# Building the residual weights of two up-projection halves per tile with an accumulating DMA instead of a VectorE subtraction

A Trainium2 kernel in raw Bass, reviewed for correctness before it was run.

## The reference

~~~python
import jax, jax.numpy as jnp
from jax import lax
import numpy as np
D_MODEL = 2048
BATCH = 1
SEQ = 256
DEPTH = 1
CHUNK = 64
D_HGRN = D_MODEL // 2
HGRN_HEAD_DIM = 128
HGRN_HEADS = D_HGRN // HGRN_HEAD_DIM
D_POOL = D_MODEL - D_HGRN
POOL_WINDOWS = (2, 4, 8, 16)
N_POOL_GROUPS = len(POOL_WINDOWS)
POOL_GROUP_DIM = D_POOL // N_POOL_GROUPS
D_IN = 4 * D_HGRN + D_POOL
D_FF = 5632
RMS_EPS = 1e-6
kernel_name = "hymba_style_hgrn2_pool_macaron_block"
def rmsnorm(x, gain):
    x32 = x.astype(jnp.float32)
    y = x32 * lax.rsqrt(jnp.mean(x32 * x32, axis=-1, keepdims=True) + RMS_EPS)
    return (y * gain.astype(jnp.float32)).astype(x.dtype)
def swiglu(h, w_gate, w_up, w_down):
    return (jax.nn.silu(h @ w_gate) * (h @ w_up)) @ w_down
def hgrn2_mixer(q, f_logit, i, g, lb, g_norm):
    b_sz, t_len, _ = q.shape
    n_chunks = t_len // CHUNK
    f = lb.astype(jnp.float32) + (1.0 - lb.astype(jnp.float32)) * jax.nn.sigmoid(f_logit.astype(jnp.float32))
    log_f = jnp.log(f)
    k = 1.0 - f
    def to_chunks(a):
        a = a.astype(jnp.float32).reshape(b_sz, n_chunks, CHUNK, HGRN_HEADS, HGRN_HEAD_DIM)
        return a.transpose(1, 0, 3, 2, 4)
    qs, ks, vs, gs = to_chunks(q), to_chunks(k), to_chunks(i), to_chunks(log_f)
    causal = jnp.tril(jnp.ones((CHUNK, CHUNK), dtype=bool))
    def step(state, xs):
        qc, kc, vc, gc = xs
        cum = jnp.cumsum(gc, axis=2)
        diff = cum[:, :, :, None, :] - cum[:, :, None, :, :]
        decay = jnp.exp(jnp.where(causal[None, None, :, :, None], diff, -jnp.inf))
        scores = jnp.einsum('bhtd,bhsd,bhtsd->bhts', qc, kc, decay)
        o_intra = jnp.einsum('bhts,bhsv->bhtv', scores, vc)
        o_inter = jnp.einsum('bhtk,bhkv->bhtv', qc * jnp.exp(cum), state)
        last = cum[:, :, -1:, :]
        new_state = jnp.exp(last[:, :, 0, :])[..., None] * state + jnp.einsum(
            'bhsk,bhsv->bhkv', kc * jnp.exp(last - cum), vc)
        return new_state, o_intra + o_inter
    state0 = jnp.zeros((b_sz, HGRN_HEADS, HGRN_HEAD_DIM, HGRN_HEAD_DIM), jnp.float32)
    _, o = lax.scan(step, state0, (qs, ks, vs, gs))
    o = o.transpose(1, 0, 3, 2, 4).reshape(b_sz, t_len, HGRN_HEADS, HGRN_HEAD_DIM)
    o = rmsnorm(o, g_norm).reshape(b_sz, t_len, D_HGRN)
    return (o * jax.nn.silu(g.astype(jnp.float32))).astype(q.dtype)
def pool_mixer(u, w_pool, pool_scale):
    t_len = u.shape[1]
    u32 = u.astype(jnp.float32)
    pos = jnp.arange(t_len, dtype=jnp.int32)
    outs = []
    for gi, w in enumerate(POOL_WINDOWS):
        seg = u32[..., gi * POOL_GROUP_DIM:(gi + 1) * POOL_GROUP_DIM]
        csum = jnp.cumsum(seg, axis=1)
        csum_prev = jnp.pad(csum, ((0, 0), (w, 0), (0, 0)))[:, :t_len]
        count = jnp.minimum(pos + 1, w).astype(jnp.float32)[None, :, None]
        pooled = (csum - csum_prev) / count - seg
        outs.append(jnp.einsum('btc,cd->btd', pooled, w_pool[gi].astype(jnp.float32)))
    y = jnp.concatenate(outs, axis=-1) * pool_scale.astype(jnp.float32)
    return y.astype(u.dtype)
def setup_inputs(seed: int = 0) -> dict:
    key = jax.random.key(seed)
    ks = jax.random.split(key, 20)
    n = jax.random.normal
    def gain(k, d):
        return 1.0 + 0.02 * n(k, (DEPTH, d), jnp.float32)
    return {
        "x": n(ks[0], (BATCH, SEQ, D_MODEL), jnp.float32),
        "ffn1_pre_g": gain(ks[1], D_MODEL),
        "ffn1_w_gate": n(ks[2], (DEPTH, D_MODEL, D_FF), jnp.float32) * D_MODEL ** -0.5,
        "ffn1_w_up": n(ks[3], (DEPTH, D_MODEL, D_FF), jnp.float32) * D_MODEL ** -0.5,
        "ffn1_w_down": n(ks[4], (DEPTH, D_FF, D_MODEL), jnp.float32) * D_FF ** -0.5,
        "ffn1_post_g": gain(ks[5], D_MODEL),
        "mix_pre_g": gain(ks[6], D_MODEL),
        "w_in": n(ks[7], (DEPTH, D_MODEL, D_IN), jnp.float32) * D_MODEL ** -0.5,
        "hgrn_lb_logits": n(ks[8], (DEPTH + 1, D_HGRN), jnp.float32),
        "hgrn_g_norm": gain(ks[9], HGRN_HEAD_DIM),
        "w_pool": n(ks[10], (DEPTH, N_POOL_GROUPS, POOL_GROUP_DIM, POOL_GROUP_DIM), jnp.float32) * POOL_GROUP_DIM ** -0.5,
        "pool_scale": gain(ks[11], D_POOL),
        "w_out": n(ks[12], (DEPTH, D_MODEL, D_MODEL), jnp.float32) * D_MODEL ** -0.5,
        "mix_post_g": gain(ks[13], D_MODEL),
        "ffn2_pre_g": gain(ks[14], D_MODEL),
        "ffn2_w_gate": n(ks[15], (DEPTH, D_MODEL, D_FF), jnp.float32) * D_MODEL ** -0.5,
        "ffn2_w_up": n(ks[16], (DEPTH, D_MODEL, D_FF), jnp.float32) * D_MODEL ** -0.5,
        "ffn2_w_down": n(ks[17], (DEPTH, D_FF, D_MODEL), jnp.float32) * D_FF ** -0.5,
        "ffn2_post_g": gain(ks[18], D_MODEL),
    }
def reference(x, ffn1_pre_g, ffn1_w_gate, ffn1_w_up, ffn1_w_down, ffn1_post_g,
              mix_pre_g, w_in, hgrn_lb_logits, hgrn_g_norm, w_pool, pool_scale,
              w_out, mix_post_g, ffn2_pre_g, ffn2_w_gate, ffn2_w_up, ffn2_w_down,
              ffn2_post_g):
    lb_all = jnp.cumsum(jax.nn.softmax(hgrn_lb_logits.astype(jnp.float32), axis=0), axis=0)
    split_at = [D_HGRN, 2 * D_HGRN, 3 * D_HGRN, 4 * D_HGRN]
    for l in range(DEPTH):
        h = swiglu(rmsnorm(x, ffn1_pre_g[l]), ffn1_w_gate[l], ffn1_w_up[l], ffn1_w_down[l])
        x = x + 0.5 * rmsnorm(h, ffn1_post_g[l])
        h = rmsnorm(x, mix_pre_g[l])
        proj = h @ w_in[l]
        q, f_logit, i, g, u = jnp.split(proj, split_at, axis=-1)
        y_rec = hgrn2_mixer(q, f_logit, i, g, lb_all[l], hgrn_g_norm[l])
        y_pool = pool_mixer(u, w_pool[l], pool_scale[l])
        y = jnp.concatenate([y_rec, y_pool], axis=-1) @ w_out[l]
        x = x + rmsnorm(y, mix_post_g[l])
        h = swiglu(rmsnorm(x, ffn2_pre_g[l]), ffn2_w_gate[l], ffn2_w_up[l], ffn2_w_down[l])
        x = x + 0.5 * rmsnorm(h, ffn2_post_g[l])
    return x
_drawn_inputs = setup_inputs
def setup_inputs(seed=0):
    import zlib
    import numpy as np
    out = dict(_drawn_inputs(seed))
    spreads = {}
    factors = {'ffn1_pre_g': 3.28,
     'ffn1_post_g': 4.731,
     'hgrn_g_norm': 24.148,
     'pool_scale': 18.369,
     'mix_post_g': 10.977,
     'ffn2_pre_g': 18.521,
     'ffn2_post_g': 35.168}
    for name, (base, spread) in spreads.items():
        noise = np.random.default_rng([zlib.crc32(name.encode()), seed]).standard_normal(out[name].shape)
        drawn = base * np.exp(spread * noise) if base else spread * noise
        out[name] = __import__('jax').numpy.asarray(drawn.astype(out[name].dtype))
    for name, factor in factors.items():
        out[name] = (out[name] * factor).astype(out[name].dtype)
    return out
~~~

## The kernel before

This version passed the check below.

Parts that the change does not touch are left out, as marked.

~~~python
import concourse.bass as bass
from concourse import mybir
from concourse.alu_op_type import AluOpType as ALU
from contextlib import ExitStack
P = 128
SEQ, D, FF = 256, 2048, 5632
TOK = SEQ // P
KC = D // P
FC = FF // P
NT = 512
FTILES = FF // NT
DN = D // NT
DH = D // 2
HEADS = DH // P
INTILES = 5 * DH // NT
WINDOWS = (2, 4, 8, 16)
WMAX = max(WINDOWS)
EPS = 1e-6
LEVELS = (1, 2, 4, 8, 16, 32, 64)
RAW = 4
RING = 4
AHEAD = RING - 1
U1 = 0
D1 = U1 + 16 * FTILES
IN = D1 + 2 * FC
OUT = IN + 8 * INTILES
U2 = OUT + 2 * KC
D2 = U2 + 16 * FTILES
END = D2 + 2 * FC
G_FFN1, G_MIX, G_FFN2, LB0, LB1, PSC = 0, 16, 32, 48, 56, 64
VROWS = 72
VEARLY = G_MIX
TB = (4, 5, 6)
JUNK = 7
def build(nc, x_d, g1pre_d, w1g_d, w1u_d, w1d_d, g1post_d, mixpre_d, win_d, lb_d, gnorm_d,
          wpool_d, psc_d, wout_d, mixpost_d, g2pre_d, w2g_d, w2u_d, w2d_d, g2post_d, out_d):
    f32 = mybir.dt.float32
    f32r = mybir.dt.float32r
    i32 = mybir.dt.int32
    ACT = mybir.ActivationFunctionType
    AX = mybir.AxisListType
    K = 1024
    base = (nc.sbuf_base + 63) // 64 * 64
    def at(name, kib, shape, dt=f32):
        return nc.alloc_sbuf_tensor_at(name, shape, dt, offset=base + int(kib * K))
    raw = at("raw", 0, [P, RAW, 2048])
    whi = at("whi", 32, [P, RING, 1024], f32r)
    wlo = at("wlo", 48, [P, RING, 1024], f32r)
    hT_hi = at("hT_hi", 64, [P, FC, SEQ], f32r)
    hT_lo = at("hT_lo", 108, [P, FC, SEQ], f32r)
    xT_hi = at("xT_hi", 152, [P, KC, SEQ], f32r)
    xT_lo = at("xT_lo", 168, [P, KC, SEQ], f32r)
    x = at("x", 184, [P, TOK, D])
    nat = at("nat", 200, [P, TOK, NT])
    ident = at("ident", 204, [P, P])
    vrow = at("vrow", 204.5, [P, P])
    vcol = at("vcol", 205, [P, VROWS])
    ss = at("ss", 205.5, [P, 6, TOK, DN])
    ms = at("ms", 205.75, [P, 6, TOK])
    rr = at("rr", 205.875, [P, 6, TOK])
    mhalf = at("mhalf", 206, [P, TOK * HEADS])
    lbt = at("lbt", 206.125, [P, 6, HEADS])
    hss = at("hss", 206.375, [P, TOK, HEADS])
    hms = at("hms", 206.5, [P, TOK, HEADS])
    hrr = at("hrr", 206.625, [P, TOK, HEADS])
    yg = at("yg", 152, [P, DN, TOK, NT])
    gpost = at("gpost", 168, [P, D])
    yT_hi = hT_hi
    yT_lo = hT_lo
    vrest = at("vrest", 64, [P, P])
    T = at("T", 64, [P, HEADS, SEQ])
    pooledT = at("pooledT", 64, [P, HEADS, SEQ])
    u_sb = at("u_sb", 72, [P, TOK, DH])
    qP = at("qP", 80, [P, HEADS, SEQ])
    osq = at("osq", 80, [P, TOK, DH])
    kR = at("kR", 88, [P, HEADS, SEQ])
    orn = at("orn", 88, [P, TOK, DH])
    v_sb = at("v_sb", 96, [P, TOK, DH])
    mask = at("mask", 104, [P, len(LEVELS), P])
    wp_sb = at("wp_sb", 108, [P, 8, 256])
    S = at("S", 124, [P, HEADS, 3 * P])
    sg = at("sg", 136, [P, TOK, DH])
    band = at("band", 144, [P, len(WINDOWS), SEQ + P])
    gn_sb = at("gn_sb", 150.5, [P, P])
    with ExitStack() as ctx:
        ps = [ctx.enter_context(nc.psum_tensor(f"ps{i}", [P, NT], f32)) for i in range(8)]
        def sem(name):
            return ctx.enter_context(nc.semaphore(name))
        raw_in = [sem(f"raw_in{i}") for i in range(RAW)]
        hi_ready, lo_ready = sem("hi_ready"), sem("lo_ready")
        w_used = sem("w_used")
        x_in = [sem(f"x_in{i}") for i in range(DN)]
        vec_in, vrest_in, gain_in, mixw_in = sem("vec_in"), sem("vrest_in"), sem("gain_in"), sem("mixw_in")
        ident_ok, consts_ok = sem("ident_ok"), sem("consts_ok")
        vcol_tr, vcol_ok = sem("vcol_tr"), sem("vcol_ok")
        silu_ok, h_ok = sem("silu_ok"), sem("h_ok")
        h_tr, h_hi, h_lo = sem("h_tr"), sem("h_hi"), sem("h_lo")
        y_done, y_free, y_sq = sem("y_done"), sem("y_free"), sem("y_sq")
        ms_ok, r_ok = sem("ms_ok"), sem("r_ok")
        xn_ok, x_sq = sem("xn_ok"), sem("x_sq")
        x_tr, x_hi, x_lo = sem("x_tr"), sem("x_hi"), sem("x_lo")
        dv, gp = sem("dv"), sem("gp")
        nat_ok, in_tr, in_ev, fk_ok = sem("nat_ok"), sem("in_tr"), sem("in_ev"), sem("fk_ok")
        lb_in, lb_exp = sem("lb_in"), sem("lb_exp")
        lev_ready, lev_done, s_last = sem("lev_ready"), sem("lev_done"), sem("s_last")
        o_done, o_sq, hms_ok, hr_ok, orn_ok = (sem(n) for n in ("o_done", "o_sq", "hms_ok", "hr_ok", "orn_ok"))
        pool_mm, pool_ev, wp_mm, yp_hi, yp_lo = (sem(n) for n in ("pool_mm", "pool_ev", "wp_mm", "yp_hi", "yp_lo"))
        yrec_ok, yr_tr, yr_hi, yr_lo = (sem(n) for n in ("yrec_ok", "yr_tr", "yr_hi", "yr_lo"))
        out_ok = sem("out_ok")
        block = ctx.enter_context(nc.Block())
        in_cols = [DH + NT * t for t in range(2)] + [NT * t for t in range(2)] + \
                  [2 * DH + NT * t for t in range(2)] + [4 * DH + NT * t for t in range(2)] + \
                  [3 * DH + NT * t for t in range(2)]
        out_kc = list(range(KC // 2, KC)) + list(range(KC // 2))
        def flat(ap):
            return ap.rearrange("p a b -> p (a b)")
        @block.sync
        def _(sp):
            def load(first_half, src, chunks, j=0):
                n = first_half // 2
                if not (isinstance(j, int) and first_half + 16 * j < 2 * RAW):
                    sp.wait_ge(lo_ready, j * 16 + (first_half - 2 * RAW + 2))
                dst = raw[:, n % RAW, :].rearrange("p (c f) -> p c f", c=chunks)
                sp.dma_start(dst, src).then_inc(raw_in[n % RAW], 16)
            def up_tile(b, j, wg, wu):
                for m, w in enumerate((wg, wu)):
                    rows = w[0].rearrange("(c p) f -> p c f", p=P)
                    for q in range(4):
                        if b == U1 and isinstance(j, int) and m == 0 and q:
                            load_x(q)
                        load(b + 8 * m + 2 * q, rows[:, 4 * q:4 * q + 4, bass.ds(j * NT, NT)], 4, j)
            def up(b, wg, wu):
                up_tile(b, 0, wg, wu)
                with sp.Fori(1, FTILES) as j:
                    up_tile(b, j, wg, wu)
            def down(b, w, order):
                rows = w[0].rearrange("(c p) n -> p c n", p=P)
                for i in range(2):
                    for n in range(0, len(order), 2):
                        load(b + len(order) * i + n, rows[:, order[n]:order[n] + 2, 1024 * i:1024 * (i + 1)], 2)
            xv = x_d[0].rearrange("(t p) d -> p t d", p=P)
            def load_x(n):
                cols = slice(n * NT, (n + 1) * NT)
                sp.dma_start(x[:, :, cols], xv[:, :, cols]).then_inc(x_in[n], 16)
            sp.dma_start(vrow[0:VEARLY, :], g1pre_d.rearrange("a (c p) -> (a c) p", p=P)).then_inc(vec_in, 16)
            load_x(0)
            up_tile(U1, 0, w1g_d, w1u_d)
            with sp.Fori(1, FTILES) as j:
                up_tile(U1, j, w1g_d, w1u_d)
            down(D1, w1d_d, list(range(FC)))
            rows = win_d[0].rearrange("(c p) f -> p c f", p=P)
            for t in range(INTILES):
                for q in range(4):
                    load(IN + 8 * t + 2 * q, rows[:, 4 * q:4 * q + 4, in_cols[t]:in_cols[t] + NT], 4)
            down(OUT, wout_d, out_kc)
            up(U2, w2g_d, w2u_d)
            down(D2, w2d_d, list(range(FC)))
            ov = out_d[0].rearrange("(t p) d -> p t d", p=P)
            for n in range(DN):
                sp.wait_ge(xn_ok, TOK * DN * 2 + TOK * (n + 1))
                sp.dma_start(ov[:, :, n * NT:(n + 1) * NT], x[:, :, n * NT:(n + 1) * NT]).then_inc(out_ok, 16)
            sp.wait_ge(out_ok, 16 * DN)
        @block.gpsimd
        def _(pool):
            count = [0]
            def link(ins):
                count[0] += 1
                ins.then_inc(gp, 1)
                pool.wait_ge(gp, count[0])
            link(nc.gpsimd.memset(ident[:], 0.0))
            nc.gpsimd.affine_select(out=ident[:], in_=ident[:], compare_op=ALU.not_equal, fill=1.0, base=0,
                                    pattern=[[-1, P]], channel_multiplier=1).then_inc(ident_ok, 1)
            link(nc.gpsimd.memset(mhalf[:], -0.5))
            def inv_root(k, half):
                pool.wait_ge(ms_ok, k + 1)
                ins = nc.gpsimd.tensor_tensor(rr[:, k, :], ms[:, k, :], mhalf[:, 0:TOK], ALU.pow)
                if half:
                    link(ins)
                    ins = nc.gpsimd.tensor_scalar(rr[:, k, :], rr[:, k, :], 0.5, None, ALU.mult)
                ins.then_inc(r_ok, 1)
            def load_gain(b, gain):
                pool.wait_ge(w_used, b)
                pool.dma_start(gpost[:], gain[0:1, :].broadcast_to([P, D])).then_inc(gain_in, 16)
            inv_root(0, False)
            load_gain(D1, g1post_d)
            inv_root(1, True)
            pool.wait_ge(w_used, IN)
            pool.dma_start(gn_sb[:], gnorm_d[0:1, :].broadcast_to([P, P])).then_inc(mixw_in, 16)
            pool.dma_start(wp_sb[:], wpool_d[0].rearrange("g (c p) d -> p (g c) d", p=P)).then_inc(mixw_in, 16)
            inv_root(2, False)
            for wi, w in enumerate(WINDOWS):
                link(nc.gpsimd.memset(band[:, wi, :], 1.0 / w))
                for t in range(w - 1):
                    link(nc.gpsimd.memset(band[:, wi, t:t + 1], 1.0 / (t + 1)))
                for c0, n in ((0, SEQ), (SEQ, P)):
                    b = band[:, wi, c0:c0 + n]
                    link(nc.gpsimd.affine_select(out=b, in_=b, compare_op=ALU.is_ge, fill=0.0, base=0,
                                                 pattern=[[1, n]], channel_multiplier=-1))
                    link(nc.gpsimd.affine_select(out=b, in_=b, compare_op=ALU.is_ge, fill=0.0, base=w - 1,
                                                 pattern=[[-1, n]], channel_multiplier=1))
                    link(nc.gpsimd.tensor_tensor(b[:, 0:P], b[:, 0:P], ident[:], ALU.subtract))
            for li, m in enumerate(LEVELS):
                link(nc.gpsimd.memset(mask[:, li, :], 1.0))
                n = P // (2 * m)
                for blk in range(2):
                    v = mask[:, li, 64 * blk:64 * blk + 64].rearrange("p (j m) -> p j m", m=m)
                    link(nc.gpsimd.affine_select(out=v, in_=v, compare_op=ALU.is_ge, fill=0.0, base=0,
                                                 pattern=[[-2 * m, n], [0, m]], channel_multiplier=1))
                    ins = nc.gpsimd.affine_select(out=v, in_=v, compare_op=ALU.is_ge, fill=0.0, base=m - 1,
                                                  pattern=[[2 * m, n], [0, m]], channel_multiplier=-1)
                    if li < len(LEVELS) - 1 or blk == 0:
                        link(ins)
            ins.then_inc(consts_ok, 1)
            pool.wait_ge(hms_ok, 1)
            nc.gpsimd.tensor_tensor(flat(hrr[:]), flat(hms[:]), mhalf[:], ALU.pow).then_inc(hr_ok, 1)
            load_gain(OUT, mixpost_d)
            inv_root(3, False)
            inv_root(4, False)
            load_gain(D2, g2post_d)
            inv_root(5, True)
        @block.scalar
        def _(act):
            def hi(g, j=0):
                if isinstance(j, int) and g + 16 * j >= END:
                    return
                act.wait_ge(raw_in[g // 2 % RAW], j * 32 + 16 * (g // 2 // RAW + 1))
                if not (isinstance(j, int) and g + 16 * j < RING):
                    act.wait_ge(w_used, j * 16 + (g - RING + 1))
                nc.scalar.activation(whi[:, g % RING, :], raw[:, g // 2 % RAW, 1024 * (g % 2):1024 * (g % 2 + 1)],
                                     ACT.Copy).then_inc(hi_ready, 1)
            squares = {x_sq: 0, y_sq: 0}
            before = []
            def square(dst, src, signal):
                if before:
                    act.wait_ge(*before[-1])
                squares[signal] += 1
                before.append((signal, squares[signal]))
                nc.scalar.activation(ps[JUNK][:], src, ACT.Square, accum_out=dst).then_inc(signal, 1)
            def x_hi_part(step, g0, s):
                act.wait_ge(x_tr, 8 * step + s + 1)
                for c in range(2):
                    k = 2 * s + c
                    ins = nc.scalar.activation(xT_hi[:, k, :], ps[TB[s % 3]][:, c * SEQ:(c + 1) * SEQ],
                                               ACT.Copy, scale=vcol[:, g0 + k:g0 + k + 1])
                ins.then_inc(x_hi, 1)
            def x_square(k, step, n):
                for t in range(TOK):
                    if step:
                        act.wait_ge(xn_ok, TOK * DN * (step - 1) + TOK * n + t + 1)
                    square(ss[:, k, t, n:n + 1], x[:, t, n * NT:(n + 1) * NT], x_sq)
            def hidden_hi(f, j):
                for c in range(2):
                    act.wait_ge(h_tr, j * 2 + (2 * FTILES * f + 1 + c))
                    nc.scalar.activation(flat(hT_hi[:, bass.ds(j * 4 + 2 * c, 2), :]), ps[4 + c][:],
                                         ACT.Copy).then_inc(h_hi, 1)
            def up_tile(b, j):
                f, k, step = (0, 0, 0) if b == U1 else (1, 4, 2)
                first = isinstance(j, int)
                for h in range(16):
                    if first and 6 <= h < 6 + DN:
                        x_square(k, step, h - 6)
                    if not first and h == 4:
                        hidden_hi(f, j - 1)
                    if h == (13 if first else 8):
                        act.wait_ge(w_used, j * 16 + (b + 8))
                        if first:
                            act.wait_ge(r_ok, k + 1)
                        for t in range(TOK):
                            nc.scalar.activation(nat[:, t, :], ps[t][:], ACT.Silu,
                                                 scale=rr[:, k, t:t + 1]).then_inc(silu_ok, 1)
                    hi(b + h + AHEAD, j)
                    if first and h < KC // 2 - 2:
                        x_hi_part(step, G_FFN2 if f else G_FFN1, h + 2)
            def up(b):
                up_tile(b, 0)
                with act.Fori(1, FTILES) as j:
                    up_tile(b, j)
                hidden_hi(0 if b == U1 else 1, FTILES - 1)
            def y_squares(k, d, b, i, n):
                if n:
                    act.wait_ge(w_used, b)
                else:
                    act.wait_ge(y_done, 2 * d + i + 1)
                for t in range(TOK):
                    square(ss[:, k, t, 2 * i + n:2 * i + n + 1], ps[2 * n + t][:], y_sq)
            def pair_end(k, d, b, i):
                y_squares(k, d, b, i, 0)
                y_squares(k, d, b, i, 1)
                hi(b + AHEAD - 1)
            def down(b, d, k):
                for i in range(2):
                    for h in range(FC - 1):
                        hi(b + FC * i + h + AHEAD)
                    pair_end(k, d, b + FC * (i + 1), i)
            for row, vec in ((G_MIX, mixpre_d), (G_FFN2, g2pre_d), (LB0, lb_d), (PSC, psc_d)):
                rows = vec.rearrange("a (c p) -> (a c) p", p=P)
                act.dma_start(vrest[row - VEARLY:row - VEARLY + rows.shape[0], :], rows).then_inc(vrest_in, 16)
            act.wait_ge(vcol_ok, 1)
            x_hi_part(0, G_FFN1, 0)
            x_hi_part(0, G_FFN1, 1)
            for g in range(AHEAD):
                hi(g)
            up(U1)
            down(D1, 0, 1)
            x_hi_part(1, G_MIX, 0)
            x_hi_part(1, G_MIX, 1)
            for p in range(8 * INTILES):
# ... lines 308 to 310 left out
                if p == 10:
                    act.wait_ge(lb_in, 1)
                    nc.scalar.activation(lbt[:, 0:2, :], lbt[:, 0:2, :], ACT.Exp).then_inc(lb_exp, 1)
                if 1 <= t <= 4 and h == 4:
                    act.wait_ge(in_tr, t)
                    dst, fn = (T, ACT.Sigmoid) if t <= 2 else (qP, ACT.Copy)
                    h0 = 4 * ((t - 1) % 2)
                    for c in range(2):
                        nc.scalar.activation(flat(dst[:, h0 + 2 * c:h0 + 2 * c + 2, :]), ps[4 + c][:],
                                             fn).then_inc(in_ev, 1)
                if p == 65:
                    act.wait_ge(lev_done, len(LEVELS) + 2)
                    for c in range(2):
                        nc.scalar.activation(S[:, 4 * c:4 * c + 4, 2 * P:3 * P],
                                             ps[6 + c][:].rearrange("p (h t) -> p h t", h=4),
                                             ACT.Copy).then_inc(s_last, 1)
                if p == 68:
                    act.wait_ge(o_done, 1)
                    for c in range(4):
                        nc.scalar.activation(osq[:, c // 2, NT * (c % 2):NT * (c % 2 + 1)], ps[4 + c][:],
                                             ACT.Square).then_inc(o_sq, 1)
                if p == 73:
                    act.wait_ge(pool_mm, 1)
                    for c in range(2):
                        nc.scalar.activation(flat(pooledT[:, 2 * c:2 * c + 2, :]), ps[4 + c][:],
                                             ACT.Copy).then_inc(pool_ev, 1)
                if p == 76:
                    act.wait_ge(wp_mm, 1)
                    for c in range(8):
                        ins = nc.scalar.activation(yT_hi[:, 8 + c, :], ps[4 + c // 2][:, SEQ * (c % 2):SEQ * (c % 2 + 1)],
                                                   ACT.Copy, scale=vcol[:, PSC + c:PSC + c + 1])
                        if c % 2:
                            ins.then_inc(yp_hi, 1)
                hi(IN + p + AHEAD)
                if p < KC // 2 - 2:
                    x_hi_part(1, G_MIX, p + 2)
                if h == 7:
# ... lines 348 to 350 left out
                    if 1 <= t <= 3:
                        act.wait_ge(in_tr, t)
                    dst = nat if t < 4 else (v_sb, u_sb, sg)[(t - 4) // 2]
                    c0 = 0 if t < 4 else NT * (t % 2)
                    for b in range(TOK):
                        nc.scalar.activation(dst[:, b, c0:c0 + NT], ps[2 * (t % 2) + b][:],
                                             ACT.Silu if t >= 8 else ACT.Copy,
                                             scale=rr[:, 2, b:b + 1]).then_inc(nat_ok, 1)
            for i in range(2):
                for h in range(KC):
                    if i == 0 and h in (0, 4):
                        act.wait_ge(yr_tr, h // 4 + 1)
                        for c in range(2):
                            nc.scalar.activation(flat(yT_hi[:, h + 2 * c:h + 2 * c + 2, :]), ps[4 + h // 2 + c][:],
                                                 ACT.Copy).then_inc(yr_hi, 1)
                    if h < KC - 1:
                        hi(OUT + KC * i + h + AHEAD)
                pair_end(3, 1, OUT + KC * (i + 1), i)
            x_hi_part(2, G_FFN2, 0)
            x_hi_part(2, G_FFN2, 1)
            up(U2)
            down(D2, 2, 5)
        @block.vector
        def _(dve):
            count = [0]
            V = nc.vector
            def link(ins):
                count[0] += 1
                ins.then_inc(dv, 1)
                dve.wait_ge(dv, count[0])
            def lo(g, j=0):
                if isinstance(j, int) and g + 16 * j >= END:
                    return
                dve.wait_ge(hi_ready, j * 16 + (g + 1))
                V.tensor_tensor(wlo[:, g % RING, :], raw[:, g // 2 % RAW, 1024 * (g % 2):1024 * (g % 2 + 1)],
                                whi[:, g % RING, :].bitcast(f32), ALU.subtract).then_inc(lo_ready, 1)
            def x_lo_part(step, g0, s):
                dve.wait_ge(x_hi, 8 * step + s + 1)
# ... lines 389 to 391 left out
                                                 scalar=vcol[:, g0 + k:g0 + k + 1], in1=xT_hi[:, k, :].bitcast(f32),
                                                 op0=ALU.mult, op1=ALU.subtract)
                ins.then_inc(x_lo, 1)
            def mean_square(k, signal, n):
                dve.wait_ge(signal, n)
                link(V.tensor_reduce(out=ms[:, k, :], in_=ss[:, k, :, :], op=ALU.add, axis=AX.X))
                V.tensor_scalar(ms[:, k, :], ms[:, k, :], 1.0 / D, EPS, ALU.mult, ALU.add).then_inc(ms_ok, 1)
            def hidden_lo(f, j):
                for c in range(2):
                    dve.wait_ge(h_hi, j * 2 + (2 * FTILES * f + 1 + c))
                    V.tensor_tensor(flat(hT_lo[:, bass.ds(j * 4 + 2 * c, 2), :]), ps[4 + c][:],
                                    flat(hT_hi[:, bass.ds(j * 4 + 2 * c, 2), :]).bitcast(f32),
                                    ALU.subtract).then_inc(h_lo, 1)
            def up_tile(b, j):
                f, k, step = (0, 0, 0) if b == U1 else (1, 4, 2)
                first = isinstance(j, int)
                for h in range(16):
                    if first and h == 11:
                        mean_square(k, x_sq, TOK * DN * (step + 1))
                    if not first and h == 4:
                        hidden_lo(f, j - 1)
                    lo(b + h + AHEAD, j)
                    if first:
                        x_after_half(step, 3, G_FFN2 if f else G_FFN1, h)
                dve.wait_ge(w_used, j * 16 + (b + 16))
                for t in range(TOK):
                    dve.wait_ge(silu_ok, j * 2 + (2 * FTILES * f + t + 1))
                    V.scalar_tensor_tensor(out=nat[:, t, :], in0=ps[2 + t][:], scalar=rr[:, k, t:t + 1],
                                           in1=nat[:, t, :], op0=ALU.mult, op1=ALU.mult).then_inc(h_ok, 1)
            def up(b):
                up_tile(b, 0)
                with dve.Fori(1, FTILES) as j:
                    up_tile(b, j)
                hidden_lo(0 if b == U1 else 1, FTILES - 1)
            def y_gain(d, i, tiles):
                for n, t in tiles:
                    dve.wait_ge(y_sq, 8 * d + 4 * i + 2 * n + t + 1)
                    c = 2 * i + n
                    V.tensor_tensor(yg[:, c, t, :], ps[2 * n + t][:], gpost[:, c * NT:(c + 1) * NT],
                                    ALU.mult).then_inc(y_free, 1)
            def pair_end(d, k, b, i, g0):
                y_gain(d, i, ((0, 0), (0, 1), (1, 0)))
                if i:
                    mean_square(k, y_sq, 8 * (d + 1))
                y_gain(d, i, ((1, 1),))
                if i:
                    residual(d, k, g0)
                lo(b + AHEAD - 1)
            def residual(d, k, g0):
                dve.wait_ge(r_ok, k + 1)
                dve.wait_ge(y_free, 12 * (d + 1))
                for n in range(2 if g0 is not None else DN):
                    residual_tile(k, n)
                if g0 is not None:
                    x_lo_part(d + 1, g0, 0)
                    x_lo_part(d + 1, g0, 1)
            def residual_tile(k, n):
                for t in range(TOK):
                    xt = x[:, t, n * NT:(n + 1) * NT]
                    V.scalar_tensor_tensor(out=xt, in0=yg[:, n, t, :], scalar=rr[:, k, t:t + 1], in1=xt,
                                           op0=ALU.mult, op1=ALU.add).then_inc(xn_ok, 1)
            def x_after_half(step, k, g0, h):
                if h < KC // 2 - 2:
                    x_lo_part(step, g0, h + 2)
                if step and h in (0, 2):
                    residual_tile(k, 2 + h // 2)
            def down(b, d, k, g0):
                dve.wait_ge(gain_in, 16 * (d + 1))
                for i in range(2):
                    for h in range(FC - 1):
                        lo(b + FC * i + h + AHEAD)
                    pair_end(d, k, b + FC * (i + 1), i, g0)
            dve.wait_ge(vcol_tr, 1)
# ... lines 465 to 467 left out
            x_lo_part(0, G_FFN1, 1)
            for g in range(AHEAD):
                lo(g)
            dve.wait_ge(vcol_tr, 2)
            V.tensor_copy(vcol[:, VEARLY:VROWS], ps[3][:, 0:VROWS - VEARLY]).then_inc(vcol_ok, 1)
            up(U1)
            down(D1, 0, 1, G_MIX)
            def level_pairs(tensor, m):
                return flat(tensor[:]).rearrange("p (g two m) -> p g two m", two=2, m=m)
            def take_level(li):
                m = LEVELS[li]
                dve.wait_ge(lev_done, li + 2)
                for c in range(2):
                    for q in range(4):
                        h = 4 * c + q
                        dst = S[:, h, 0:SEQ].rearrange("p (g two m) -> p g two m", two=2, m=m)[:, :, 1, :]
                        msk = mask[:, li, :].rearrange("p (g m) -> p g m", m=m).bitcast(i32)
                        V.copy_predicated(dst, msk, ps[6 + c][:, P * q:P * (q + 1)].rearrange("p (g m) -> p g m", m=m))
            def next_level(li):
                m = LEVELS[li]
# ... lines 488 to 496 left out
            for p in range(8 * INTILES):
# ... lines 498 to 511 left out
                if t in (1, 2) and h == 5:
# ... lines 513 to 518 left out
                    V.tensor_scalar(flat(kR[:, h0:h0 + 4, :]), flat(T[:, h0:h0 + 4, :]), -1.0, 1.0,
                                    ALU.mult, ALU.add).then_inc(fk_ok, 1)
                if p == 40:
                    dve.wait_ge(lev_done, 1)
# ... lines 523 to 535 left out
                if p == 69:
                    dve.wait_ge(o_sq, 4)
                    link(V.tensor_reduce(out=hss[:], in_=osq[:].rearrange("p t (h v) -> p t h v", v=P),
                                         op=ALU.add, axis=AX.X))
                    V.tensor_scalar(hms[:], hss[:], 1.0 / P, EPS, ALU.mult, ALU.add).then_inc(hms_ok, 1)
                if p == 70:
                    dve.wait_ge(hr_ok, 1)
# ... lines 543 to 557 left out
                if p == 75:
                    dve.wait_ge(nat_ok, 18)
                    for b in range(TOK):
                        V.tensor_tensor(orn[:, b, 0:NT], orn[:, b, 0:NT], sg[:, b, 0:NT], ALU.mult).then_inc(yrec_ok, 1)
                if p == 77:
                    for c in range(4):
# ... lines 564 to 574 left out
            for b in range(TOK):
                V.tensor_tensor(orn[:, b, NT:DH], orn[:, b, NT:DH], sg[:, b, NT:DH], ALU.mult).then_inc(yrec_ok, 1)
            for i in range(2):
                for h in range(KC):
# ... lines 579 to 592 left out
        def _(pe):
# ... lines 594 to 598 left out
            def narrow_half(g, j, n, banks, wait=None):
                pe.wait_ge(lo_ready, j * 16 + (g + 1))
                for c in range(2):
                    k = 2 * n + c
# ... lines 603 to 605 left out
                ins.then_inc(w_used, 1)
            def wide_tile(g, n, first, last, k, a_hi, a_lo, i=0, free=None):
                for t in range(TOK):
                    if free is not None:
                        pe.wait_ge(y_free, i * 4 + (free + 2 * n + t + 1))
                    ins = three(ps[2 * n + t][:], a_hi[:, k, t * P:(t + 1) * P], a_lo[:, k, t * P:(t + 1) * P],
                                g % RING, n * NT, first, last)
                return ins
            def wide_pair(b, order, a_hi, a_lo, free, before, i=0, per=0):
                last = len(order) - 1
                for h, k in enumerate(order[:-2]):
                    before(h)
                    pe.wait_ge(lo_ready, i * per + (b + h + 1))
                    for n in range(2):
                        ins = wide_tile(b + h, n, h == 0, False, k, a_hi, a_lo, i, free if h == 0 else None)
                    ins.then_inc(w_used, 1)
                pe.wait_ge(lo_ready, i * per + (b + last + 1))
                for n in range(2):
                    for h in (last - 1, last):
                        ins = wide_tile(b + h, n, False, h == last, order[h], a_hi, a_lo)
                        if n and h < last:
                            ins.then_inc(w_used, 1)
                    if n == 0:
# ... lines 629 to 658 left out
            def hidden(f, j):
                pe.wait_ge(h_ok, j * 2 + (2 * FTILES * f + 2))
                if not isinstance(j, int) or j:
                    pe.wait_ge(h_lo, j * 2 + 2 * FTILES * f)
                transpose_tile(nat, 0, (4, 5), h_tr, True)
            def up_tile(b, j):
                f, step = (0, 0) if b == U1 else (1, 2)
                first = isinstance(j, int)
                for h in range(16):
                    if not first and h == 3:
                        hidden(f, j - 1)
                    if first and h < 8:
                        x_before_half(step, h)
                    if first and not f and h == 1:
                        n = VROWS - VEARLY
                        pe.wait_ge(vrest_in, 64)
                        nc.tensor.transpose(ps[3][:, 0:n], vrest[0:n, :], ident[0:n, 0:n]).then_inc(vcol_tr, 1)
                    if first and not f and h == 8:
                        pe.wait_ge(vcol_ok, 2)
                    if h == 0 and (f or not first):
                        pe.wait_ge(silu_ok, j * 2 + 2 * FTILES * f)
                    if h == 8 and (f or not first):
                        pe.wait_ge(h_ok, j * 2 + 2 * FTILES * f)
                    narrow_half(b + h, j, h % 8, ps[0:2] if h < 8 else ps[2:4])
            def up(b):
                up_tile(b, 0)
                with pe.Fori(1, FTILES) as j:
                    up_tile(b, j)
                hidden(0 if b == U1 else 1, FTILES - 1)
            def down(b, d):
                pe.sem_inc(y_free, 4)
                f = 0 if b == D1 else 1
                pe.wait_ge(h_lo, 2 * FTILES * (f + 1) - 2)
                def before(h):
                    if h == FC - 4:
                        pe.wait_ge(h_lo, 2 * FTILES * (f + 1))
                with pe.Fori(0, 2) as i:
                    wide_pair(b, list(range(FC)), hT_hi, hT_lo, 12 * d, before, i, FC)
            pe.wait_ge(ident_ok, 1)
            pe.wait_ge(vec_in, 16)
            nc.tensor.transpose(ps[0][:, 0:VEARLY], vrow[0:VEARLY, :], ident[0:VEARLY, 0:VEARLY]).then_inc(vcol_tr, 1)
            up(U1)
            down(D1, 0)
            for p in range(8 * INTILES):
                t, h = p // 8, p % 8
                if t == 0:
                    x_before_half(1, h)
                if h == 0 and t >= 2:
                    pe.wait_ge(nat_ok, 2 * (t - 1))
                narrow_half(IN + p, 0, h, ps[2 * (t % 2):2 * (t % 2) + 2])
                if 1 <= t <= 4 and h == 2:
                    pe.wait_ge(nat_ok, 2 * t)
                    if t > 1:
                        pe.wait_ge(in_ev, 2 * (t - 1))
                    transpose_tile(nat, 0, (4, 5), in_tr, False)
                if p == 37:
# ... lines 715 to 721 left out
                    ins.then_inc(lev_done, 1)
                if p >= 41 and (p - 41) % 3 == 0 and (p - 41) // 3 < len(LEVELS):
                    li = (p - 41) // 3
                    m = LEVELS[li]
# ... lines 726 to 784 left out
_INS = ["x", "ffn1_pre_g", "ffn1_w_gate", "ffn1_w_up", "ffn1_w_down", "ffn1_post_g", "mix_pre_g", "w_in",
        "hgrn_lb_logits", "hgrn_g_norm", "w_pool", "pool_scale", "w_out", "mix_post_g", "ffn2_pre_g",
        "ffn2_w_gate", "ffn2_w_up", "ffn2_w_down", "ffn2_post_g"]
_OUTS = [((1, SEQ, D), "float32")]
def kernel(**inputs):
# ... lines 790 to 795 left out
    for name in _INS:
        a = _np.ascontiguousarray(inputs[name])
        arrays[f"in_{name}_dram"] = a
        args.append(nc.dram_tensor(f"in_{name}_dram", a.shape, _mybir.dt.from_np(a.dtype), kind="ExternalInput").ap())
    for i, (shape, dtype) in enumerate(_OUTS):
        dt = _mybir.dt.from_np(_np.dtype(dtype))
        args.append(nc.dram_tensor(f"out_{i}_dram", shape, dt, kind="ExternalOutput").ap())
# ... lines 803 to 806 left out
~~~

## The change

In every looped gate/up tile, halves 5 and 13 no longer have their low part computed by VectorE. ScalarE writes minus the rounded weight into the half's `wlo` slot, and a GpSimd-issued DMA adds the original weights from DRAM onto it through the fp32 alias `wacc`, leaving `w - hi`. VectorE only passes the half on by raising `lo_ready`, and TensorE additionally waits on `acc_in`. This takes two of sixteen subtractions per tile off VectorE while the rest of the pipeline keeps its counts.

~~~diff
--- before.py
+++ after.py
@@ -29,8 +29,9 @@
 END = D2 + 2 * FC
 G_FFN1, G_MIX, G_FFN2, LB0, LB1, PSC = 0, 16, 32, 48, 56, 64
 VROWS = 72
 VEARLY = G_MIX
+BY_DMA = (5, 13)
 TB = (4, 5, 6)
 JUNK = 7
 def build(nc, x_d, g1pre_d, w1g_d, w1u_d, w1d_d, g1post_d, mixpre_d, win_d, lb_d, gnorm_d,
           wpool_d, psc_d, wout_d, mixpost_d, g2pre_d, w2g_d, w2u_d, w2d_d, g2post_d, out_d):
@@ -45,8 +46,9 @@
         return nc.alloc_sbuf_tensor_at(name, shape, dt, offset=base + int(kib * K))
     raw = at("raw", 0, [P, RAW, 2048])
     whi = at("whi", 32, [P, RING, 1024], f32r)
     wlo = at("wlo", 48, [P, RING, 1024], f32r)
+    wacc = at("wacc", 48, [P, RING, 1024])
     hT_hi = at("hT_hi", 64, [P, FC, SEQ], f32r)
     hT_lo = at("hT_lo", 108, [P, FC, SEQ], f32r)
     xT_hi = at("xT_hi", 152, [P, KC, SEQ], f32r)
     xT_lo = at("xT_lo", 168, [P, KC, SEQ], f32r)
@@ -88,8 +90,9 @@
             return ctx.enter_context(nc.semaphore(name))
         raw_in = [sem(f"raw_in{i}") for i in range(RAW)]
         hi_ready, lo_ready = sem("hi_ready"), sem("lo_ready")
         w_used = sem("w_used")
+        neg_ok, acc_in = sem("neg_ok"), sem("acc_in")
         x_in = [sem(f"x_in{i}") for i in range(DN)]
         vec_in, vrest_in, gain_in, mixw_in = sem("vec_in"), sem("vrest_in"), sem("gain_in"), sem("mixw_in")
         ident_ok, consts_ok = sem("ident_ok"), sem("consts_ok")
         vcol_tr, vcol_ok = sem("vcol_tr"), sem("vcol_ok")
@@ -180,9 +183,20 @@
                 ins.then_inc(r_ok, 1)
             def load_gain(b, gain):
                 pool.wait_ge(w_used, b)
                 pool.dma_start(gpost[:], gain[0:1, :].broadcast_to([P, D])).then_inc(gain_in, 16)
+            def residual_halves(b, wg, wu):
+                f = 0 if b == U1 else 1
+                with pool.Fori(1, FTILES) as j:
+                    for m, (h, w) in enumerate(zip(BY_DMA, (wg, wu))):
+                        c = 2 * (h % 8)
+                        rows = w[0].rearrange("(c p) f -> p c f", p=P)
+                        dst = wacc[:, (b + h) % RING, :].rearrange("p (c f) -> p c f", c=2)
+                        pool.wait_ge(neg_ok, j * 2 + (2 * (FTILES - 1) * f + m - 1))
+                        pool.dma_start(dst, rows[:, c:c + 2, bass.ds(j * NT, NT)],
+                                       accum_op=ALU.add).then_inc(acc_in, 16)
             inv_root(0, False)
+            residual_halves(U1, w1g_d, w1u_d)
             load_gain(D1, g1post_d)
             inv_root(1, True)
             pool.wait_ge(w_used, IN)
             pool.dma_start(gn_sb[:], gnorm_d[0:1, :].broadcast_to([P, P])).then_inc(mixw_in, 16)
@@ -215,8 +229,9 @@
             nc.gpsimd.tensor_tensor(flat(hrr[:]), flat(hms[:]), mhalf[:], ALU.pow).then_inc(hr_ok, 1)
             load_gain(OUT, mixpost_d)
             inv_root(3, False)
             inv_root(4, False)
+            residual_halves(U2, w2g_d, w2u_d)
             load_gain(D2, g2post_d)
             inv_root(5, True)
         @block.scalar
         def _(act):
@@ -227,8 +242,12 @@
                 if not (isinstance(j, int) and g + 16 * j < RING):
                     act.wait_ge(w_used, j * 16 + (g - RING + 1))
                 nc.scalar.activation(whi[:, g % RING, :], raw[:, g // 2 % RAW, 1024 * (g % 2):1024 * (g % 2 + 1)],
                                      ACT.Copy).then_inc(hi_ready, 1)
+            def hi_and_minus(g, j):
+                hi(g, j)
+                nc.scalar.activation(wlo[:, g % RING, :], raw[:, g // 2 % RAW, 1024 * (g % 2):1024 * (g % 2 + 1)],
+                                     ACT.Copy, scale=-1.0).then_inc(neg_ok, 1)
             squares = {x_sq: 0, y_sq: 0}
             before = []
             def square(dst, src, signal):
                 if before:
@@ -267,9 +286,12 @@
                             act.wait_ge(r_ok, k + 1)
                         for t in range(TOK):
                             nc.scalar.activation(nat[:, t, :], ps[t][:], ACT.Silu,
                                                  scale=rr[:, k, t:t + 1]).then_inc(silu_ok, 1)
-                    hi(b + h + AHEAD, j)
+                    if not first and h + AHEAD in BY_DMA:
+                        hi_and_minus(b + h + AHEAD, j)
+                    else:
+                        hi(b + h + AHEAD, j)
                     if first and h < KC // 2 - 2:
                         x_hi_part(step, G_FFN2 if f else G_FFN1, h + 2)
             def up(b):
                 up_tile(b, 0)
@@ -409,9 +431,14 @@
                     if first and h == 11:
                         mean_square(k, x_sq, TOK * DN * (step + 1))
                     if not first and h == 4:
                         hidden_lo(f, j - 1)
-                    lo(b + h + AHEAD, j)
+                    if not first and h + AHEAD in BY_DMA:
+                        m = BY_DMA.index(h + AHEAD)
+                        dve.wait_ge(neg_ok, j * 2 + (2 * (FTILES - 1) * f + m - 1))
+                        dve.sem_inc(lo_ready, 1)
+                    else:
+                        lo(b + h + AHEAD, j)
                     if first:
                         x_after_half(step, 3, G_FFN2 if f else G_FFN1, h)
                 dve.wait_ge(w_used, j * 16 + (b + 16))
                 for t in range(TOK):
@@ -678,8 +705,10 @@
                     if h == 0 and (f or not first):
                         pe.wait_ge(silu_ok, j * 2 + 2 * FTILES * f)
                     if h == 8 and (f or not first):
                         pe.wait_ge(h_ok, j * 2 + 2 * FTILES * f)
+                    if not first and h in BY_DMA:
+                        pe.wait_ge(acc_in, j * 32 + (32 * (FTILES - 1) * f + 16 * BY_DMA.index(h) - 16))
                     narrow_half(b + h, j, h % 8, ps[0:2] if h < 8 else ps[2:4])
             def up(b):
                 up_tile(b, 0)
                 with pe.Fori(1, FTILES) as j:
~~~

## The check

The check is the build for the chip, then a run in the instruction-level simulator with its race detector on. The run must end, and the outputs must be finite and agree with the reference within bounds. The ways it can end:

A. it passes
B. a data race: two accesses to the same memory (SBUF, PSUM or DRAM) that nothing orders, a PSUM bank conflict among them
C. a semaphore race: a wait that different increments can meet, or an increment or clear that is not ordered with a wait and can change what the wait sees
D. deadlock or hang: instructions wait on each other for ever, whether the build finds the cycle, the simulator stops, or the run times out
E. NaN or inf turns up in an output or on the way
F. wrong values: finite, but they differ from the reference by more than the check allows
G. a read of memory that was never written or still holds another tile's data, or an access out of bounds
H. the build refuses the kernel: no space, an operand or instruction that the hardware rules do not allow, or a check of the builder such as low-precision accumulation
I. the chip stops the program with an error

## The review, before the run

**Mixed increments of `lo_ready` (highest risk).** Before the change, every increment came from a VectorE `tensor_tensor`, which completes in order. Now `dve.sem_inc(lo_ready, 1)` stands among them, guarded only by `neg_ok`. The PSUM page of the Trainium skill says that semaphore operations run on the sequencer and wait only for earlier instructions to be dispatched, not completed.

Trace trip j, with counts relative to the tile. At h=1, VectorE issues `lo(4)`. At h=2 it waits for `neg_ok`, then increments. `neg_ok` follows ScalarE's `hi(5)` and the negation, and those need only `w_used` >= 2. Nothing waits for `lo(4)` to finish.

TensorE's half 4 waits for `lo_ready` >= 5. That value can come from lo 0–4, or from lo 0–3 plus the bare increment. In the second case TensorE reads `wlo` slot 0 while VectorE still writes it. Halves 12 and 13 have the same shape.

By the skill's figures, two ScalarE passes over 1024 elements take about 2 µs and one fp32 subtraction about 1.2 µs. The values would usually come out right, but that is timing, not order. The kernel's own `link` chains and the `before` chain in `square` show that later issue on an engine is not taken as proof of earlier completion. `pe.sem_inc(y_free, 4)` is no precedent, because PE attaches no other `y_free` increment to its matmuls.

**`raw` reuse.** SP's reload of the slot holding halves 4 and 5 needs count 6. That takes lo 0–4 plus the bare increment, so both readers are covered there. Earlier thresholds share the ambiguity above if several subtractions are queued.

**`neg_ok` counts.** There are two increments per trip over ten trips. At j=1 the waits are 1 and 2; at j=10 the last is 20. The second FFN adds 2*(FTILES-1) = 20. Safe.

**`acc_in` counts.** The waits are 16 and 32 at j=1 and 48 at j=2, and the second FFN adds 320. Two DMAs never overlap. The DMA for half 13 needs `hi(13)`, which needs `w_used` >= 10. That lies past half 5, where TensorE already waited for the first DMA. The next trip's half 5 likewise follows half 13. Safe.

**`wlo`/`wacc` slot.** ScalarE overwrites slot 1 only after `w_used` shows half g-4 consumed. The DMA waits on `neg_ok`, TensorE waits on `acc_in`, and the next `lo(9)` follows `hi(9)`, which follows half 5. Safe apart from the count above.

**Indices.** `c = 2 * (h % 8)` gives chunks 10 and 11 for both weights. The raw layout puts the same chunks in the second half of load q=2. All phase bases are multiples of 4, so `(b + h) % RING` matches `g % RING`. `h + AHEAD` hits 5 and 13 at h=2 and h=10 in the same trip. Safe.

**Deadlock.** GpSimd enters the loop after `inv_root(0)` or `inv_root(4)`, and `load_gain` already had to wait for the end of the tiles. ScalarE's negation needs only halves 0–1 or 0–9, so no cycle forms.

**DMA legality.** The DMA is GpSimd-issued, fp32 to fp32, which fits the skill's DMA rule that accumulation belongs to SWDGE. The destination names each element once. Some risk remains that the build objects to DMA-written fp32 bytes being read as f32r, although `wacc` is a separate tensor.

**Numerics.** Rounding is symmetric under negation, so `-hi + w` equals the old difference. That residual is short, so the missing f32r rounding should cost nothing. The DMA reads bytes ScalarE has written, so no NaN is read.

The least trusted place is `dve.sem_inc(lo_ready, 1)` next to an unfinished `lo`. A run would pass only if the detector treats sequencer increments as completing in engine order.

A 34%, B 9%, C 42%, D 2%, E 1%, F 2%, G 1%, H 8%, I 1%

Forecast: C.

## The result

The version failed with a semaphore race.

~~~text
SemaphoreRace: DVE (I-2393) increments semaphore 105:lo_ready from 21 to 22 and is not ordered after PE (I-3860)'s wait for it >= 19, which can be met by DVE (I-2367) (incremented it to 19) and also by this update: on hardware the wait may pass after either.
~~~

## The repair

A later version passed the same check. Against the failing version:

~~~diff
--- before.py
+++ after.py
@@ -41,19 +41,18 @@
     ACT = mybir.ActivationFunctionType
     AX = mybir.AxisListType
     K = 1024
     base = (nc.sbuf_base + 63) // 64 * 64
     def at(name, kib, shape, dt=f32):
         return nc.alloc_sbuf_tensor_at(name, shape, dt, offset=base + int(kib * K))
     raw = at("raw", 0, [P, RAW, 2048])
     whi = at("whi", 32, [P, RING, 1024], f32r)
     wlo = at("wlo", 48, [P, RING, 1024], f32r)
-    wacc = at("wacc", 48, [P, RING, 1024])
     hT_hi = at("hT_hi", 64, [P, FC, SEQ], f32r)
     hT_lo = at("hT_lo", 108, [P, FC, SEQ], f32r)
     xT_hi = at("xT_hi", 152, [P, KC, SEQ], f32r)
     xT_lo = at("xT_lo", 168, [P, KC, SEQ], f32r)
     x = at("x", 184, [P, TOK, D])
     nat = at("nat", 200, [P, TOK, NT])
     ident = at("ident", 204, [P, P])
     vrow = at("vrow", 204.5, [P, P])
     vcol = at("vcol", 205, [P, VROWS])
@@ -180,23 +179,23 @@
                 if half:
                     link(ins)
                     ins = nc.gpsimd.tensor_scalar(rr[:, k, :], rr[:, k, :], 0.5, None, ALU.mult)
                 ins.then_inc(r_ok, 1)
             def load_gain(b, gain):
                 pool.wait_ge(w_used, b)
                 pool.dma_start(gpost[:], gain[0:1, :].broadcast_to([P, D])).then_inc(gain_in, 16)
             def residual_halves(b, wg, wu):
                 f = 0 if b == U1 else 1
-                with pool.Fori(1, FTILES) as j:
+                for j in range(1, FTILES):
                     for m, (h, w) in enumerate(zip(BY_DMA, (wg, wu))):
                         c = 2 * (h % 8)
                         rows = w[0].rearrange("(c p) f -> p c f", p=P)
-                        dst = wacc[:, (b + h) % RING, :].rearrange("p (c f) -> p c f", c=2)
+                        dst = wlo[:, (b + h) % RING, :].rearrange("p (c f) -> p c f", c=2)
                         pool.wait_ge(neg_ok, j * 2 + (2 * (FTILES - 1) * f + m - 1))
                         pool.dma_start(dst, rows[:, c:c + 2, bass.ds(j * NT, NT)],
                                        accum_op=ALU.add).then_inc(acc_in, 16)
             inv_root(0, False)
             residual_halves(U1, w1g_d, w1u_d)
             load_gain(D1, g1post_d)
             inv_root(1, True)
             pool.wait_ge(w_used, IN)
             pool.dma_start(gn_sb[:], gnorm_d[0:1, :].broadcast_to([P, P])).then_inc(mixw_in, 16)
@@ -429,18 +428,19 @@
                 first = isinstance(j, int)
                 for h in range(16):
                     if first and h == 11:
                         mean_square(k, x_sq, TOK * DN * (step + 1))
                     if not first and h == 4:
                         hidden_lo(f, j - 1)
                     if not first and h + AHEAD in BY_DMA:
                         m = BY_DMA.index(h + AHEAD)
                         dve.wait_ge(neg_ok, j * 2 + (2 * (FTILES - 1) * f + m - 1))
+                        dve.wait_ge(lo_ready, j * 16 + (b + h + AHEAD))
                         dve.sem_inc(lo_ready, 1)
                     else:
                         lo(b + h + AHEAD, j)
                     if first:
                         x_after_half(step, 3, G_FFN2 if f else G_FFN1, h)
                 dve.wait_ge(w_used, j * 16 + (b + 16))
                 for t in range(TOK):
                     dve.wait_ge(silu_ok, j * 2 + (2 * FTILES * f + t + 1))
                     V.scalar_tensor_tensor(out=nat[:, t, :], in0=ps[2 + t][:], scalar=rr[:, k, t:t + 1],
~~~

## Which parts matter

Each of these was run through the same check:

- only the part of the repair at lines 189 to 189 (from `with pool.Fori(1, FTILES) as j:`) of the failing version: failed with a semaphore race, as before
- only the part of the repair at lines 193 to 193 (from `dst = wacc[:, (b + h) % RING, :].rearrange("p (c f) -> p c f", c=2)`) of the failing version: failed with a semaphore race, as before
- only the part of the repair at lines 438 to 438 (from `dve.sem_inc(lo_ready, 1)`) of the failing version: read memory that it had not written, or went out of bounds ("RuntimeError: Attempt to read data for sbuf tensor wacc_52 (id: 9) accessed memory that's potentially conflicting with /   - wlo_51 (line 46, ")
- the repair without its part at lines 50 to 50 (from `wacc = at("wacc", 48, [P, RING, 1024])`) of the failing version: passed the check
- the repair without its part at lines 189 to 189 (from `with pool.Fori(1, FTILES) as j:`) of the failing version: passed the check
- the repair without its part at lines 438 to 438 (from `dve.sem_inc(lo_ready, 1)`) of the failing version: failed with a semaphore race, as before

## Why

**The fault.** Line 438, `dve.sem_inc(lo_ready, 1)`, puts a bare increment among increments that are attached to VectorE subtractions. The only guard in front of it is `dve.wait_ge(neg_ok, ...)`. That wait shows what ScalarE has finished and says nothing of the last three `lo` instructions that VectorE issued before it.

**The arithmetic.** `lo(g)` should raise `lo_ready` to g+1. "From 21 to 22" is therefore global half 21. With `b = U1 = 0` that is j=1, and `h + AHEAD = 5` means h=2. In VectorE's code order:

- `lo(18)` comes at h=15 of tile 0 and raises the count to 19 (I-2367).
- The two `scalar_tensor_tensor` of tile 0 follow.
- `lo(19)` and `lo(20)` come at h=0 and h=1 of trip 1.
- The bare increment comes next (I-2393).

No wait in that stretch is for `lo_ready`.

**What the guard does prove.** At j=1 VectorE waits for `neg_ok` >= 2 + (0 - 1) = 1. ScalarE raises it after `hi(5, j)`, which waited for `w_used` >= 16 + (5 - 4 + 1) = 18. The 18th `w_used` comes from TensorE's half 17, after its wait for `lo_ready` >= 18. So TensorE's waits up to 18 are ordered before the bare increment.

The next wait, >= 19 for half 18, is not ordered. It can be met by `lo(16)`, `lo(17)` and `lo(18)` of this tile. It can also be met by `lo(16)`, `lo(17)` and the bare increment while `lo(18)` still writes `wlo` slot 2. This is the wait the tool names. By the same count the waits for 20 and 21 are open too, and half 13 repeats the pattern; the message does not list them.

**What cures it.** The repair adds `dve.wait_ge(lo_ready, j * 16 + (b + h + AHEAD))` before the increment. At j=1, h=2 this is 21, so `lo(18)` to `lo(20)` have all completed before the count goes to 22. No lower threshold can then be reached through the bare increment. This is real ordering and not merely a quieter checker. The runs agree: the repair without this part still fails with the semaphore race.

**A second fault behind it.** With only line 438 repaired, the check stops at a read through `wacc` that is "potentially conflicting with" `wlo`. ScalarE writes -hi into the bytes under the name `wlo`. The accumulating DMA must read its destination, and it reads those bytes as `wacc`, another tensor allocated at the same offset of 48 KiB. Changing line 193 so that `dst` comes from `wlo` gives the write and the read one tensor. The addresses are the same before and after, so against this message the part answers the checker's ownership rule. It also changes the dtype of the DMA's destination from float32 to float32r.

**What the repair can do without, one at a time.** Replacing `with pool.Fori(1, FTILES) as j:` by a Python loop is not needed, since the repair without it passed. Removing the `wacc` allocation is not needed either, since the repair without that part passed. Lines 189 or 193 alone left the race as it was.

**Not settled.** The smallest repair the evidence points to is lines 438 and 193 together, with lines 50 and 189 left alone. That pair by itself was not run, nor was the full repair without line 193.

## On a chip

The race could do harm on a chip: the PSUM page cited in the review says a sequencer instruction's increment can fire while earlier engine work is in flight, so TensorE could multiply with a `wlo` slot that VectorE has not finished. Whether the real timing ever opens that window is not shown. The `wacc`/`wlo` conflict looks like the checker's objection only, because both names cover the same bytes in the code; no chip run supports this.

## The review in hindsight

The letter and the line were right. The deciding step was "Nothing waits for `lo(4)` to finish", together with "those need only `w_used` >= 2". Those two facts also give the tool's threshold: relative to the tile, TensorE's waits up to 2 are ordered and the wait for 3, which is 19 in trip 1, is the first open one. The review worked out the nearest case, half 4 and count 5, and noted that earlier thresholds share the ambiguity, but did not carry its own number through to the first open wait.

There is one real flaw. The review closed the alias with "Safe apart from the count above" and "The DMA reads bytes ScalarE has written, so no NaN is read", and gave G 1%. It assumed that a read through `wacc` counts as a read of what was written through `wlo`. The code gave grounds to doubt it: two separate `alloc_sbuf_tensor_at` names at offset 48, and `accum_op=ALU.add`, which makes the DMA read its destination under a name that nothing had written first. The run with only line 438 repaired failed exactly there.

## What to carry to other kernels

When an instruction that signalled on completion is replaced by a bare semaphore increment on the same engine, find what proves that the engine's earlier increments of that semaphore have completed. If nothing does, and no other engine raises that semaphore, a wait for the exact previous count before adding one supplies that proof, as it did here. An accumulating DMA also reads its destination, so give it the same tensor object through which the bytes were written; a second allocation at the same address was refused here. Once the first reported fault is repaired, check again, for a second may stand behind it.
